# A change to a kernel

A Trainium2 kernel in Tile. Each change is traced through the code before it is run; then its result is given, and at the end why.

## The inputs

From the reference program:

~~~python
D_MODEL = 2048
BATCH = 1
SEQ = 256
DEPTH = 2
CHUNK = 64
N_MIXERS = 2
N_HEADS = 16
HEAD_DIM = D_MODEL // N_HEADS
Q_BLOCK = 128
SGU_CHUNK = 128
SGU_WIDTH = D_MODEL
SGU_GROUPS = 16
SGU_GROUP_DIM = SGU_WIDTH // SGU_GROUPS
D_FF = 4 * D_MODEL
N_FOX = (DEPTH + 1) // 2
N_SGU = DEPTH // 2
EPS = 1e-6
NEG_INF = -1e30
kernel_name = "fox_gmlp_interleaved_hybrid"
_drawn_inputs = setup_inputs
def setup_inputs(seed: int = 0) -> dict:
    key = jax.random.key(seed)
    ks = jax.random.split(key, 20)
    f32 = jnp.float32
    d_in = D_MODEL ** -0.5
    x = jax.random.normal(ks[0], (BATCH, SEQ, D_MODEL), f32)
    g_mix = 1.0 + 0.05 * jax.random.normal(ks[1], (DEPTH, D_MODEL), f32)
    g_mlp = 1.0 + 0.05 * jax.random.normal(ks[2], (DEPTH, D_MODEL), f32)
    fox_w_in = d_in * jax.random.normal(ks[3], (N_FOX, D_MODEL, 3 * D_MODEL + N_HEADS), f32)
    fox_b_f = jnp.linspace(2.0, 6.0, N_HEADS, dtype=f32)[None, :] + 0.1 * jax.random.normal(ks[4], (N_FOX, N_HEADS), f32)
    fox_g_q = 1.0 + 0.05 * jax.random.normal(ks[5], (N_FOX, HEAD_DIM), f32)
    fox_g_k = 1.0 + 0.05 * jax.random.normal(ks[6], (N_FOX, HEAD_DIM), f32)
    fox_w_out = d_in * jax.random.normal(ks[7], (N_FOX, D_MODEL, D_MODEL), f32)
    sgu_w_in = d_in * jax.random.normal(ks[8], (N_SGU, D_MODEL, 2 * SGU_WIDTH), f32)
    sgu_b_in = 0.02 * jax.random.normal(ks[9], (N_SGU, 2 * SGU_WIDTH), f32)
    sgu_g_v = 1.0 + 0.05 * jax.random.normal(ks[10], (N_SGU, SGU_GROUPS, SGU_GROUP_DIM), f32)
    sgu_w_s = 0.5 * SGU_CHUNK ** -0.5 * jax.random.normal(ks[11], (N_SGU, SGU_GROUPS, SGU_CHUNK, SGU_CHUNK), f32)
    sgu_b_s = 1.0 + 0.1 * jax.random.normal(ks[12], (N_SGU, SGU_GROUPS, SGU_CHUNK), f32)
    sgu_w_out = SGU_WIDTH ** -0.5 * jax.random.normal(ks[13], (N_SGU, SGU_WIDTH, D_MODEL), f32)
    mlp_w1 = d_in * jax.random.normal(ks[14], (DEPTH, D_MODEL, D_FF), f32)
    mlp_w2 = 0.5 * D_FF ** -0.5 * jax.random.normal(ks[15], (DEPTH, D_FF, D_MODEL), f32)
    return {"x": x, "g_mix": g_mix, "g_mlp": g_mlp,
            "fox_w_in": fox_w_in, "fox_b_f": fox_b_f, "fox_g_q": fox_g_q, "fox_g_k": fox_g_k, "fox_w_out": fox_w_out,
            "sgu_w_in": sgu_w_in, "sgu_b_in": sgu_b_in, "sgu_g_v": sgu_g_v, "sgu_w_s": sgu_w_s, "sgu_b_s": sgu_b_s, "sgu_w_out": sgu_w_out,
            "mlp_w1": mlp_w1, "mlp_w2": mlp_w2}
def setup_inputs(seed=0):
    import zlib
    import numpy as np
    out = dict(_drawn_inputs(seed))
    spreads = {}
    factors = {'fox_g_q': 3.941, 'fox_g_k': 4.481, 'sgu_b_in': 5.017, 'sgu_g_v': 6.966}
    for name, (base, spread) in spreads.items():
        noise = np.random.default_rng([zlib.crc32(name.encode()), seed]).standard_normal(out[name].shape)
        drawn = base * np.exp(spread * noise) if base else spread * noise
        out[name] = __import__('jax').numpy.asarray(drawn.astype(out[name].dtype))
    for name, factor in factors.items():
        out[name] = (out[name] * factor).astype(out[name].dtype)
    return out
~~~

## The kernel

This version passes the check below. Parts that the changes do not touch are left out, as marked.

~~~python
from contextlib import ExitStack
from itertools import chain, islice
import concourse.bass as bass
import concourse.tile as tile
from concourse import mybir
from concourse.masks import make_identity
F32 = mybir.dt.float32
F32R = mybir.dt.float32r
AF = mybir.ActivationFunctionType
ALU = mybir.AluOpType
AX = mybir.AxisListType
P = 128
D = 2048
S = 256
NT = S // P
KB = D // P
HEADS = 16
HD = D // HEADS
DFF = 4 * D
NSL = 512
GH = 4
EPS = 1e-6
NEG_INF = -1e30
C_GMIX0, C_GMLP0, C_GMIX1, C_GMLP1 = 0, 16, 32, 48
C_GQ, C_GK, C_GV, C_BU, C_BF = 64, 65, 66, 82, 98
N_PAR = 114
HALF = 1024
STAGE_BUFS = 4
SPLIT_BUFS = 4
SPLIT_AHEAD = 3
LOAD_AHEAD = SPLIT_AHEAD + STAGE_BUFS - 1
MC = 8
class Build:
# ... lines 34 to 40 stand in the diff
        self.split = {}
        self.staged = {}
    def load(self, i):
        if i >= len(self.halves) or i in self.staged or callable(self.halves[i]):
            return
        st = self.p_stage.tile([P, HALF], F32, name="w_stage")
        self.staged[i] = st
        src = self.halves[i]
        for sl in self.pieces(i):
            self.nc.sync.dma_start(out=st[:, sl], in_=src[:, sl])
    def sum_up(self, i):
        for fn in self.sums.get(i, ()):
            fn()
    def split_hi(self, i):
# ... lines 55 to 58 left out
        hi = self.p_split.tile([P, HALF], F32R, name="w_hi", bufs=SPLIT_BUFS + 1)
        self.split[i] = [hi, None]
        for sl in self.pieces(i):
            self.nc.scalar.copy(out=hi[:, sl], in_=self.staged[i][:, sl])
    def split_lo(self, i):
        if i >= len(self.halves):
            return
        st, hi = self.staged[i], self.split[i][0]
        lo = self.split[i][1] = self.p_split.tile([P, HALF], F32R, name="w_lo")
        for sl in self.pieces(i):
            self.nc.vector.tensor_tensor(out=lo[:, sl], in0=st[:, sl], in1=hi[:, sl].bitcast(F32), op=ALU.subtract)
    def pieces(self, i):
        n = 2 if i < 2 else 1
        w = HALF // n
# ... lines 73 to 105 stand in the diff
        o = getattr(self, opnd)
        ws = slice((kb % 8) * P, (kb % 8 + 1) * P)
        nc.tensor.matmul(out=acc, lhsT=hi[:, ws], rhs=o[:, kb, :, :].rearrange("p a s -> p (a s)"),
                         start=(kb == 0), stop=False)
        nc.tensor.matmul(out=acc[:, 0:S], lhsT=lo[:, ws], rhs=o[:, kb, 0, :], start=False, stop=(kb == KB - 1))
    def chunk_w(self, src, opnd, done):
        i = len(self.halves)
        self.halves += [src[:, 0:HALF], src[:, HALF:]]
        acc = []
        for h in range(2):
            def work(h=h):
                if not acc:
# ... lines 118 to 131 stand in the diff
        r = self.small.tile([P, n], F32, name=name)
        nc.vector.tensor_scalar(out=v, in0=ss, scalar1=inv, scalar2=EPS, op0=ALU.mult, op1=ALU.add)
        nc.gpsimd.tensor_tensor(out=r, in0=v, in1=self.mhalf[:, 0:n], op=ALU.pow)
        return r
    def square_sum(self, ss, t, n):
        junk = self.tmp.tile([P, 2, S], F32, name="m_a").rearrange("p a s -> p (a s)")
        self.nc.scalar.activation(out=junk, in_=self.x[:, t, n * NSL:(n + 1) * NSL], func=AF.Square,
                                  accum_out=ss[:, t, n:n + 1])
    def total_rsqrt(self, ss, key):
        tot = self.small.tile([P, NT], F32, name="tot_" + key)
        self.nc.vector.tensor_reduce(out=tot, in_=ss, axis=AX.X, op=ALU.add)
        self.r[key] = self.rsqrt(tot, NT, 1.0 / D, "r_" + key)
# ... lines 144 to 146 left out
    def put_scaled(self, src, gcol, kb):
        nc = self.nc
        g = self.par[:, gcol + kb:gcol + kb + 1]
        hi, lo = self.H[:, kb, 0, :], self.H[:, kb, 1, :]
        nc.scalar.activation(out=hi, in_=src, func=AF.Copy, scale=g)
        nc.vector.scalar_tensor_tensor(out=lo, in0=src, scalar=g, in1=hi.bitcast(F32), op0=ALU.mult, op1=ALU.subtract)
# ... lines 153 to 156 left out
    def residual(self, n, acc, scale, out=False):
        nc = self.nc
        for t in range(NT):
            w = NSL // 2 if out and n == 3 else NSL
            for a in range(0, NSL, w):
                c0 = n * NSL + a
                xs, part = self.x[:, t, c0:c0 + w], acc[t][:, a:a + w]
# ... lines 164 to 168 left out
                if out:
                    nc.sync.dma_start(out=self.out[t * P:(t + 1) * P, c0:c0 + w], in_=xs)
    def next_norm(self, n, step, gcol, key):
        nc = self.nc
        if n == 0:
            self.ss[key] = self.small.tile([P, NT, 4], F32, name="ss_" + key)
        for t in range(NT):
            self.square_sum(self.ss[key], t, n)
        def transposes():
            for i in range(2):
                ps = self.aux()
# ... lines 180 to 184 left out
                for j in range(2):
                    self.put_scaled(ps[:, j * S:(j + 1) * S], gcol, 4 * n + 2 * i + j)
            if n == 3:
                self.total_rsqrt(self.ss[key], key)
        return transposes
# ... lines 190 to 198 stand in the diff
                if u == 0:
                    last[g, w] = self.unit_x(src, "H", lambda acc, step, done=done: self.at(
# ... lines 201 to 207 stand in the diff
            self.at(s + 1, lambda g=g: self.fox_softmax(g))
            self.at(s + 5, lambda g=g: self.fox_pT(g, 0))
            self.at(s + 6, lambda g=g: self.fox_pT(g, 1))
            self.at(s + 7, lambda g=g: self.fox_av(g, 0))
            self.at(s + 8, lambda g=g: self.fox_av(g, 1))
        self.at(2, self.x_norm)
        self.at(9, self.alloc_a)
# ... lines 215 to 220 stand in the diff
        nc = self.nc
        ss = self.small.tile([P, NT, 4], F32, name="ss_mix0")
        for t in range(NT):
            nc.sync.dma_start(out=self.x[:, t, :], in_=self.ins["x"][:, t * D:(t + 1) * D])
# ... lines 225 to 229 left out
        self.at(8, stats)
    def fox_f(self):
        nc = self.nc
# ... lines 233 to 239 stand in the diff
            self.put_parts(wf, f[:, :, 0, :], f[:, :, 1, :])
            i = self.ident[0:2 * HEADS, :]
            nc.vector.tensor_tensor(out=sel, in0=i[:, 0:HEADS], in1=i[:, HEADS:2 * HEADS], op=ALU.add)
        def products():
            ps = self.aux()
            for kb in range(KB):
                nc.tensor.matmul(out=ps[0:2 * HEADS, :], lhsT=f[:, kb, :, :].rearrange("p a h -> p (a h)"),
                                 rhs=self.H[:, kb, :, :].rearrange("p a s -> p (a s)"),
                                 start=(kb == 0), stop=(kb == KB - 1))
            nc.scalar.copy(out=z, in_=ps[0:2 * HEADS, :])
        def by_token():
            ps = self.zf = self.aux()
            for t in range(NT):
                for a in range(2):
                    nc.tensor.matmul(out=ps[:, t * HEADS:(t + 1) * HEADS], lhsT=z[:, a * S + t * P:a * S + (t + 1) * P],
                                     rhs=sel, start=(a == 0), stop=(a == 1))
        self.at(self.now + 4, parts)
        self.at(self.now + 6, products)
        self.at(self.now + 8, by_token)
    def fox_f_gate(self):
        nc = self.nc
        n = NT * HEADS
        T = lambda name: self.small.tile([P, n], F32, name=name)
# ... lines 263 to 278 left out
    def fox_c(self):
# ... lines 280 to 286 left out
        self.c = self.small.tile([P, NT * HEADS], F32, name="c_tok")
        nc.vector.tensor_copy(out=self.c, in_=ps[:, 0:NT * HEADS])
        pt = self.aux()
        nc.tensor.matmul(out=pt[0:HEADS, 0:S], lhsT=l0, rhs=self.UO, start=True, stop=False)
        nc.tensor.matmul(out=pt[0:HEADS, P:S], lhsT=l1, rhs=U, start=False, stop=True)
        nct = self.att.tile([P, GH, P], F32, name="tt0").rearrange("p h s -> p (h s)")[0:HEADS, 0:S]
        nc.vector.tensor_scalar(out=nct, in0=pt[0:HEADS, 0:S], scalar1=-1.0, scalar2=None, op0=ALU.mult)
        nc.gpsimd.dma_start(out=self.c_dram, in_=nct)
    def fox_bias(self, g):
        nc = self.nc
        self.cb = self.att.tile([P, GH, S], F32, name="cb")
        rows = self.c_dram[g * GH:(g + 1) * GH, :].rearrange("h s -> (h s)").unsqueeze(0)
        nc.gpsimd.dma_start(out=self.cb.rearrange("p h s -> p (h s)"), in_=rows.broadcast_to([P, GH * S]))
    def fox_mask(self):
        nc, cb = self.nc, self.cb
        t0 = self.t0 = self.att.tile([P, GH, P], F32, name="tt0")
        tri = self.tri.unsqueeze(1).broadcast_to([P, GH, P])
        nc.gpsimd.tensor_tensor(out=t0, in0=cb[:, :, 0:P], in1=tri, op=ALU.add)
        nc.gpsimd.tensor_tensor(out=cb[:, :, P:S], in0=cb[:, :, P:S], in1=tri, op=ALU.add)
    def fox_qk(self, g, w, acc, step):
        nc = self.nc
# ... lines 308 to 314 stand in the diff
        nc.vector.tensor_tensor(out=sq, in0=q, in1=q, op=ALU.mult)
        ss = self.small.tile([P, NT * GH], F32, name="ss_qk")
        nc.vector.tensor_reduce(out=ss, in_=sq, axis=AX.X, op=ALU.add)
        r = self.rsqrt(ss, NT * GH, 1.0 / HD, "r_qk")
        qT = self.att.tile([P, GH, S], F32, name=nm + "T")
        setattr(self, nm + "T", qT)
        def norm():
            nc.vector.tensor_tensor(out=sq, in0=q, in1=r.unsqueeze(2).broadcast_to([P, NT * GH, HD]), op=ALU.mult)
        def transposes():
            for hp in range(2):
                ps = self.aux()
                for j in range(2):
                    for t in range(NT):
                        nc.tensor.transpose(out=ps[:, j * S + t * P:j * S + (t + 1) * P],
                                            in_=sq[:, t * GH + 2 * hp + j, :], identity=self.ident)
# ... lines 330 to 344 left out
    def fox_scores(self, g, hp):
        nc = self.nc
        if hp == 0:
            self.s = self.att.tile([P, GH, S + P], F32, name="scores")
        p0, p1 = self.aux(), self.aux()
# ... lines 350 to 363 left out
    def fox_softmax(self, g):
# ... lines 365 to 374 left out
        def norm():
            nc.vector.reciprocal(out=rden, in_=den)
            for t, sl in enumerate(parts):
                w = sl.stop - sl.start
                nc.vector.tensor_tensor(out=s[:, :, sl], in0=s[:, :, sl],
                                        in1=rden[:, t, :].unsqueeze(2).broadcast_to([P, GH, w]), op=ALU.mult)
        self.at(self.now + 2, norm)
    def fox_pT(self, g, hp):
        nc = self.nc
        if hp == 0:
            self.pT = self.att.tile([P, GH, S + P], F32, name="probsT")
        for h in (2 * hp, 2 * hp + 1):
            ps = self.aux()
# ... lines 388 to 391 left out
    def fox_av(self, g, hp):
        nc = self.nc
        ps = self.aux()
        for j in range(2):
            h = 2 * hp + j
            nc.tensor.matmul(out=ps[:, j * S:(j + 1) * S], lhsT=self.v[:, 0, h * HD:(h + 1) * HD],
                             rhs=self.pT[:, h, 0:S], start=True, stop=False)
            nc.tensor.matmul(out=ps[:, j * S + P:(j + 1) * S], lhsT=self.v[:, 1, h * HD:(h + 1) * HD],
                             rhs=self.pT[:, h, S:S + P], start=False, stop=True)
# ... lines 401 to 413 stand in the diff
        acc = []
        index = {}
        def run(parts, new):
            for c, h in new:
                index[c, h] = len(self.halves)
                self.halves.append(srcs[c][:, h * HALF:(h + 1) * HALF])
            def work():
                if not acc:
                    if late:
                        acc.extend(self.acc()[:, 0:S] for _ in range(2))
                    else:
                        bank = self.acc()
                        acc.extend((bank[:, 0:S], bank[:, S:2 * S], bank))
                for c, a, b in parts:
                    for kb in range(a, b):
                        hi, lo = self.split[index[c, kb // 8]]
                        ws = slice((kb % 8) * P, (kb % 8 + 1) * P)
                        xh, xl = self.H[:, kb, 0, :], self.H[:, kb, 1, :]
# ... lines 432 to 438 stand in the diff
            run([(0, 8, 12), (1, 0, 4)], [(0, 1)])
            yield
            run([(1, 4, 12)], [(1, 0)])
            yield
            run([(0, 12, 16), (1, 12, 16)], [(1, 1)])
        else:
            for c in range(2):
                for h in range(2):
# ... lines 447 to 453 stand in the diff
        rb2 = self.rb.unsqueeze(1).broadcast_to([P, 2, S])
        def done(acc):
            a = self.tmp.tile([P, 2, S], F32, name="m_a")
            if len(acc) == 3:
                nc.vector.scalar_tensor_tensor(out=a, in0=acc[2].rearrange("p (b s) -> p b s", s=S), scalar=0.0, in1=rb2,
                                               op0=ALU.max, op1=ALU.mult)
            else:
                for j in range(2):
                    nc.vector.scalar_tensor_tensor(out=a[:, j, :], in0=acc[j], scalar=0.0, in1=self.rb,
                                                   op0=ALU.max, op1=ALU.mult)
            nc.scalar.activation(out=a, in_=a, func=AF.Square)
            o = self.A[:, 8 * (c % 2):8 * (c % 2) + 8, :, :].rearrange("p (q k) a s -> p q k a s", q=2)[:, :, p, :, :]
            nc.scalar.copy(out=o[:, :, 0, :], in_=a)
            self.at(self.now + 1, lambda: self.quarters(c, p, a, o))
        return done
# ... lines 469 to 481 stand in the diff
    def token_r(self, key):
        nc = self.nc
        r = self.r[key]
        dg = self.tmp.tile([P, 2, S], F32, name="m_a")[:, 0, :]
        for t in range(NT):
            nc.vector.tensor_scalar(out=dg[:, t * P:(t + 1) * P], in0=self.ident, scalar1=r[:, t:t + 1], scalar2=None,
                                    op0=ALU.mult)
# ... lines 489 to 515 stand in the diff
                ("p6", "Q", 1, "b22", summed(1), ((1, n0, ALU.add),)),
                ("p7", "R", 0, "b11", summed(2), ((1, n1, ALU.subtract),)),
                ("p5", "Q", 2, "b12", summed(0), ((0, n1, ALU.subtract), (1, n1, ALU.subtract))),
# ... lines 519 to 567 stand in the diff
            acc = []
            for q in range(2):
                for h in range(2):
                    i = len(self.halves)
                    self.halves.append(self.w2_quad(l, c, n, q)[:, h * HALF:(h + 1) * HALF])
                    def work(i=i, q=q, h=h, acc=acc, n=n):
                        if not acc:
                            acc.extend(self.acc() for _ in range(NT))
                        hi, lo = self.split[i]
                        order = [(k, t) for k in range(2) for t in range(NT)]
                        for k, t in order:
                            b = 8 * (c % 2) + 4 * q + 2 * h + k
                            xh, xl = (self.A[:, b, a, t * P:(t + 1) * P] for a in range(2))
                            ws = slice(k * NSL, (k + 1) * NSL)
# ... lines 582 to 593 stand in the diff
                    yield
    def first(self, l, c):
        for p in range(4):
            b = (l * MC + c) * 8 + p
            yield from self.pair_w3([self.ins["w1"][b], self.ins["w1"][b + 4]], self.relu2(c, p), late=c == p == 0)
    @staticmethod
    def merge(a, na, b, nb):
        i = j = 0
        while i < na or j < nb:
            if j >= nb or (i < na and i * nb <= j * na):
                next(a)
                i += 1
            else:
                next(b)
                j += 1
# ... lines 609 to 616 stand in the diff
            self.SC = self.sp.tile([P, 2, 4, 4, 2, P], F32R, name="SC")
        self.at(s0, begin)
        self.at(s0 + 3, lambda: self.token_r(key))
        def ended(n, step):
            self.at(step + 2, self.next_norm(n, step, gcol, nkey))
        for _ in self.first(l, 0):
# ... lines 623 to 640 stand in the diff
                        lambda acc, step, n=n: self.sgu_v(n, acc, step))
        self.at(s0 + 14, lambda: self.token_r("mix1"))
        for kb in range(16):
            self.chunk_w(ins["sgu_u"][kb], "H", lambda acc, step, kb=kb: self.sgu_u(kb, acc, step))
        self.out_proj("sgu_out", C_GMLP1, "mlp1")
    def sgu_load(self):
        nc = self.nc
        self.end_mix()
        self.sg = self.mix()
        self.wsT = self.sg.tile([P, 16, P], F32, name="wsT")
        nc.sync.dma_start(out=self.wsT, in_=self.ins["sgu_ws"])
        self.mixT = self.sg.tile([P, 16, S], F32, name="mixT")
        self.at(self.now + 5, lambda: nc.vector.tensor_tensor(
            out=self.wsT, in0=self.wsT, in1=self.UO[:, 0:P].unsqueeze(1).broadcast_to([P, 16, P]), op=ALU.mult))
    def sgu_v(self, n, acc, step):
        nc = self.nc
        r = self.r["mix1"]
        bv = self.sg.tile([P, NSL], F32, name="bv")
        bs = self.sg.tile([P, 4, P], F32, name="bs")
        nc.scalar.dma_start(out=bv, in_=self.ins["sgu_bv"][n])
        nc.scalar.dma_start(out=bs, in_=self.ins["sgu_bs"][n])
        v = self.sg.tile([P, NT, 4, HD], F32, name="v_sg")
        sq = self.sg.tile([P, NT, 4, HD], F32, name="v_sq")
# ... lines 664 to 677 left out
        def mix():
            for gp in range(2):
                ps = self.aux()
                for j in range(2):
                    g = 2 * gp + j
                    for t in range(NT):
                        nc.tensor.matmul(out=ps[:, j * S + t * P:j * S + (t + 1) * P], lhsT=sq[:, t, g, :],
                                         rhs=self.wsT[:, 4 * n + g, :], start=True, stop=True)
                for j in range(2):
                    g = 2 * gp + j
                    gv = self.par[:, C_GV + 4 * n + g:C_GV + 4 * n + g + 1]
                    nc.vector.scalar_tensor_tensor(
                        out=self.mixT[:, 4 * n + g, :].rearrange("p (t s) -> p t s", t=NT),
                        in0=ps[:, j * S:(j + 1) * S].rearrange("p (t s) -> p t s", t=NT), scalar=gv,
                        in1=bs[:, g, :].unsqueeze(1).broadcast_to([P, NT, P]), op0=ALU.mult, op1=ALU.add)
# ... lines 693 to 695 left out
    def sgu_u(self, kb, acc, step):
        nc = self.nc
        part = self.tmp.tile([P, 2, S], F32, name="m_a")[:, 0, :]
        a = self.sg.tile([P, S], F32, name="u_a", bufs=3)
        nc.scalar.copy(out=part, in_=acc[:, S:2 * S])
        nc.vector.tensor_tensor(out=a, in0=acc[:, 0:S], in1=part, op=ALU.add)
        nc.vector.tensor_tensor(out=a, in0=a, in1=self.rb, op=ALU.mult)
        def gelu():
            nc.scalar.activation(out=a, in_=a, func=AF.Gelu_apprx_tanh, bias=self.par[:, C_BU + kb:C_BU + kb + 1])
        def gate():
            nc.vector.tensor_tensor(out=a, in0=a, in1=self.mixT[:, kb, :], op=ALU.mult)
        def parts():
            self.put_parts(a, self.A[:, kb, 0, :], self.A[:, kb, 1, :])
        self.at(step + 1, gelu)
        self.at(step + 2, gate)
        self.at(step + 3, parts)
    def run(self):
        tc, nc, ins = self.tc, self.nc, self.ins
        with ExitStack() as ctx:
            pool = lambda name, bufs, **kw: ctx.enter_context(tc.tile_pool(name=name, bufs=bufs, **kw))
            const = pool("const", 1)
            self.p_stage = pool("stage", STAGE_BUFS)
            self.p_split = pool("split", SPLIT_BUFS)
            self.small = pool("small", 1)
# ... lines 720 to 731 stand in the diff
            self.par = const.tile([P, N_PAR], F32, name="par")
            self.c_dram = dram.tile([HEADS, S], F32, name="c_dram")
            self.ident = const.tile([P, P], F32, name="ident")
            self.tri = const.tile([P, P], F32, name="tri")
            self.UO = const.tile([P, 2 * P], F32, name="UO")
            self.mhalf = const.tile([P, 8], F32, name="mhalf")
# ... lines 738 to 744 stand in the diff
            staged = [i for i, src in enumerate(self.halves) if not callable(src)]
            self.loads = {}
            for m, i in enumerate(staged):
                if m >= LOAD_AHEAD:
                    self.loads.setdefault(staged[m - STAGE_BUFS] - SPLIT_AHEAD + 1, []).append(i)
            with tc.manual_schedule():
                nc.scalar.dma_start(out=self.par, in_=ins["par"])
                nc.vector.memset(self.UO, 1.0)
                nc.vector.memset(self.mhalf, -0.5)
                xT = self.xT = self.p_a.tile([P, 2 * KB * S], F32, name="A")
                for i in range(KB // 2):
                    sl = slice(2 * i * S, 2 * (i + 1) * S)
                    nc.sync.dma_start(out=xT[:, sl], in_=ins["xT"][:, sl])
                    if i < STAGE_BUFS:
                        self.load(i)
                nc.scalar.copy(out=self.gq, in_=self.mhalf[:, 0:1])
                warm = self.aux()
# ... lines 762 to 769 left out
                for i in range(STAGE_BUFS, LOAD_AHEAD):
                    self.load(i)
                for i in range(SPLIT_AHEAD):
                    self.h_init(i)
                    self.split_hi(i)
                    self.split_lo(i)
# ... lines 776 to 784 stand in the diff
                        self.load(j)
                    if i + SPLIT_AHEAD < KB // 2:
                        self.h_init(i + SPLIT_AHEAD)
# ... lines 788 to 798 stand in the diff
    return v.reshape(n * 4, P, 4 * NSL)
def _w_chunks(w):
    n = w.shape[1] // P
    return w.reshape(KB, P, n, P).transpose(2, 1, 0, 3).reshape(n, P, KB * P)
def _lay_out(i):
    import numpy as np
    cols = lambda a: np.reshape(a, (-1, P)).T
    wi = i["fox_w_in"][0]
    qkv = wi[:, :3 * D].reshape(D, 3, 4, NSL).transpose(0, 2, 1, 3).reshape(D, 3 * D)
    sw, sb = i["sgu_w_in"][0], i["sgu_b_in"][0]
    par = [cols(i["g_mix"][0]), cols(i["g_mlp"][0]), cols(i["g_mix"][1]), cols(i["g_mlp"][1]),
           cols(i["fox_g_q"][0]), cols(i["fox_g_k"][0]), cols(i["sgu_g_v"][0]), cols(sb[:D]),
           np.broadcast_to(i["fox_b_f"][0], (P, HEADS))]
    x = i["x"][0]
    a = {
        "x": x.reshape(NT, P, D).transpose(1, 0, 2).reshape(P, NT * D),
        "xT": x.T.reshape(KB, P, S).transpose(1, 0, 2).reshape(P, KB * S),
        "par": np.concatenate(par, axis=1),
        "fox_in": _x_chunks(qkv),
        "fox_f": wi[:, 3 * D:].reshape(KB, P, HEADS).transpose(1, 0, 2).reshape(P, KB * HEADS),
        "fox_out": _x_chunks(i["fox_w_out"][0]),
# ... lines 820 to 829 left out
def kernel(**inputs):
# ... lines 831 to 835 left out
    arrays, ins = {}, {}
    for name, a in laid.items():
        arrays[f"in_{name}"] = a
        ins[name] = nc.dram_tensor(f"in_{name}", a.shape, mybir.dt.from_np(a.dtype), kind="ExternalInput").ap()
# ... lines 840 to 844 left out
~~~

## The check

Each version is built for the chip and then run in the instruction-level simulator with its race detector on. The run must end, and the outputs must be finite and agree with the reference within bounds. A version can fail by a data race, a semaphore race, a deadlock, NaN or inf, wrong values, a read of memory that it has not written, or a refusal by the build. The simulator fills memory that was never written with NaN and refuses most reads of bytes that still belong to an earlier tile. Tile gives a tile its slot at its first write; tiles of one tag take their slots in the order in which the code first writes them, while other ready work may be reordered; a deadlock over slots is found when the kernel is built. The race detector takes semaphore waits and drains, with what follows from them, as order. Queue order serves between TensorE's matmuls and transposes, except in the row-tile case below; on another engine it does not order a compute instruction's write after an earlier compute instruction's read, whatever the distance. It also counts as data races, when nothing orders them, two engines on one PSUM bank and 32-partition quadrant, reads included; two matmuls from different row tiles of one tiling mode into one bank and quadrant; and two Pool instructions in which different Q7 cores both read or both write the same 16 partitions, the cores being counted from each operand's start partition. A wait on an engine's compute instruction covers its earlier compute instructions. Most reads of SBUF or PSUM bytes last written under another tensor's name are refused, padding included.

## Change 1, to the kernel above

~~~diff
--- before.py
+++ after.py
@@ -34,7 +34,10 @@
     def __init__(self, tc, ins, out):
         self.tc, self.nc, self.ins, self.out = tc, tc.nc, ins, out
         self.halves = []
-        self.steps = []
+        self.seq = []
+        self.steps = 0
+        self.side = None
+        self.behind = {}
         self.sums = {}
         self.quads = {}
         self.tasks = {}
@@ -73,33 +76,55 @@
         return [slice(j * w, (j + 1) * w) for j in range(n)]
     def at(self, step, fn):
         self.tasks.setdefault(step, []).append(fn)
-    def unit_x(self, chunks, opnd, done, by_token=False):
+    def add(self, work, main=True):
+        self.seq.append((main, work))
+        if main:
+            self.steps += 1
+            if self.side:
+                self.side()
+    def beside(self, steps, start, count, end):
+        given = [0]
+        def side():
+            want = count * (self.steps - start) // (end - start)
+            while given[0] < min(want, count):
+                given[0] += 1
+                next(steps)
+            return count - given[0] or next(steps, 0)
+        self.side = side
+    def no_side(self):
+        assert self.side() == 0
+        self.side = None
+    def unit_x(self, chunks, opnd, done):
+        for _ in self.unit_steps(chunks, opnd, done):
+            pass
+        return self.steps - 1
+    def unit_steps(self, chunks, opnd, done, k_first=0):
         nc = self.nc
         acc = []
+        k0 = lambda c, h: k_first + c * 4 + h * 2
         for c, src in enumerate(chunks):
             for h in range(2):
                 i = len(self.halves)
                 self.halves.append(src[:, h * HALF:(h + 1) * HALF])
-                def work(i=i, k0=c * 4 + h * 2):
+                def work(i=i, k0=k0(c, h)):
                     if not acc:
                         acc.extend(self.acc() for _ in range(NT))
                     hi, lo = self.split[i]
                     o = getattr(self, opnd)
                     order = [(k, t) for k in range(2) for t in range(NT)]
-                    if by_token and k0 == KB - 2:
-                        order.sort(key=lambda kt: kt[1])
                     for k, t in order:
                         kb = k0 + k
                         ws = slice(k * NSL, (k + 1) * NSL)
                         xh = o[:, kb, 0, t * P:(t + 1) * P]
                         xl = o[:, kb, 1, t * P:(t + 1) * P]
-                        nc.tensor.matmul(out=acc[t], lhsT=xh, rhs=hi[:, ws], start=(kb == 0), stop=False)
+                        nc.tensor.matmul(out=acc[t], lhsT=xh, rhs=hi[:, ws], start=(kb == k_first), stop=False)
                         nc.tensor.matmul(out=acc[t], lhsT=xh, rhs=lo[:, ws], start=False, stop=False)
                         nc.tensor.matmul(out=acc[t], lhsT=xl, rhs=hi[:, ws], start=False, stop=(kb == KB - 1))
-                self.steps.append(work)
-        last = len(self.steps) - 1
+                self.add(work)
+                if k0(c, h) < KB - 2:
+                    yield
+        last = self.steps - 1
         self.at(last, lambda: done(acc, last))
-        return last
     def mm_w(self, i, acc, kb, opnd):
         nc = self.nc
         hi, lo = self.split[i]
@@ -118,14 +143,16 @@
                     acc.append(self.acc())
                 for kb in range(8 * h, 8 * h + 8):
                     self.mm_w(i + h, acc[0], kb, opnd)
-            self.steps.append(work)
-        last = len(self.steps) - 1
+            self.add(work)
+        last = self.steps - 1
         self.at(last, lambda: done(acc[0], last))
         return last
     def acc(self):
         return self.p_acc.tile([P, NSL], F32, name="acc")
     def aux(self):
         return self.p_aux.tile([P, NSL], F32, name="aux")
+    def sum_bank(self, name):
+        return self.p_sum.tile([P, NSL], F32, name=name)
     def rsqrt(self, ss, n, inv, name):
         nc = self.nc
         v = self.small.tile([P, n], F32, name=name + "_v")
@@ -190,9 +217,14 @@
     def fox(self):
         nc, ins = self.nc, self.ins
         last = {}
+        side = self.fox_out_first()
         for g in range(4):
             for w in range(3):
                 u = g * 3 + w
+                if u == 7:
+                    for p in range(4):
+                        self.at(self.steps - 3 + 2 * p, lambda p=p: self.fox_sums(p))
+                    self.beside(side, self.steps + 5, 28, 12 * KB // 2 + 4)
                 src = [ins["fox_in"][u * 4 + c] for c in range(4)]
                 done = (lambda acc, step, g=g, w=w: self.fox_qk(g, w, acc, step)) if w < 2 else (
                     lambda acc, step, g=g: self.fox_v(g, acc, step))
@@ -201,7 +233,7 @@
                         step + 3, lambda: done(acc, step + 3)))
                 else:
                     last[g, w] = self.unit_x(src, "H", done)
-            s = last[g, 1] + (8 if g == 0 else 5)
+            s = last[g, 1] + (8, 5, 5, 4)[g]
             self.at(last[g, 1] + 3, self.fox_mask)
             self.at(s, lambda g=g: self.fox_scores(g, 0))
             self.at(s + 1, lambda g=g: self.fox_scores(g, 1))
@@ -215,6 +247,25 @@
         self.at(3, self.fox_f)
         self.at(12, self.fox_f_gate)
         self.at(14, self.fox_c)
+    def fox_sums(self, p):
+        if p == 0:
+            self.SC = self.att.tile([P, 4, 4, 2, P], F32R, name="SC")
+        o = self.A[:, p:p + 5:4, :, :]
+        a = self.tmp.tile([P, 2, S], F32, name="m_a")
+        self.nc.vector.tensor_tensor(out=a, in0=o[:, :, 0, :].bitcast(F32), in1=o[:, :, 1, :].bitcast(F32), op=ALU.add)
+        s = self.tmp.tile([P, 2, S], F32, name="m_a").rearrange("p a (t s) -> p (a t) s", t=NT)
+        self.quarter_sums(a, s, self.SC[:, p, :, :, :])
+    def fox_out_first(self):
+        free = {}
+        w = self.ins["fox_out"]
+        for n in range(4):
+            def src(b, n=n):
+                q, h = int(b[1]) - 1, int(b[2]) - 1
+                return w[n * 4 + q].rearrange("p (k c) -> p k c", k=4)[:, :, h * S:(h + 1) * S]
+            yield from self.sum_unit(src, lambda q, t: (lambda k: tuple(
+                self.A[:, 4 * q + k, a, t * P:(t + 1) * P] for a in range(2))), lambda m: (lambda k: tuple(
+                    self.SC[:, k, m, a, :] for a in range(2))), (n * NSL, n * NSL + S), S, free,
+                lambda name: self.sum_bank("Q" if name == "Q" else "R"), main=False)
     def alloc_a(self):
         self.A = self.p_a.tile([P, KB, 2, S], F32R, name="A")
     def x_norm(self):
@@ -233,7 +284,7 @@
         wf = self.att.tile([P, GH, S + P], F32, name="scores").rearrange("p h s -> p (h s)")
         wf = wf[:, 0:KB * HEADS].rearrange("p (k h) -> p k h", h=HEADS)
         nc.sync.dma_start(out=wf, in_=self.ins["fox_f"].rearrange("p (k h) -> p k h", h=HEADS))
-        f = self.att.tile([P, KB, 2, HEADS], F32R, name="f_parts")
+        f = self.att.tile([P, KB, 2, HEADS], F32R, name="tt0")
         sel = self.small.tile([2 * HEADS, HEADS], F32, name="sel")
         z = self.att.tile([P, GH, S + P], F32, name="probsT").rearrange("p h s -> p (h s)")[0:2 * HEADS, 0:2 * S]
         def parts():
@@ -308,7 +359,8 @@
         r0 = self.r["mix0"]
         nm = "qk"[w]
         q = self.att.tile([P, NT * GH, HD], F32, name="qk_nat")
-        sq = self.att.tile([P, NT * GH, HD], F32, name="qk_sq")
+        sq = self.att.tile([P, GH, S + P], F32, name="scores").rearrange("p h s -> p (h s)")
+        sq = sq[:, 0:NT * GH * HD].rearrange("p (n d) -> p n d", d=HD)
         for t in range(NT):
             nc.scalar.activation(out=q[:, t * GH:(t + 1) * GH, :].rearrange("p h d -> p (h d)"), in_=acc[t],
                                  func=AF.Copy, scale=r0[:, t:t + 1])
@@ -401,13 +453,20 @@
         kb = g * GH + 2 * hp
         src = ps.rearrange("p (h s) -> p h s", s=S)
         self.put_parts(src, self.A[:, kb:kb + 2, 0, :], self.A[:, kb:kb + 2, 1, :])
-    def out_proj(self, name, gcol, key):
+    def out_proj(self, name, gcol, key, first=0):
+        units = []
         for n in range(4):
             def done(acc, step, n=n):
                 self.residual(n, acc, None)
                 tr = self.next_norm(n, step, gcol, key)
                 self.at(step + (2 if n < 3 else 1), tr)
-            self.unit_x([self.ins[name][n * 4 + c] for c in range(4)], "A", done)
+            units.append(self.unit_steps([self.ins[name][n * 4 + c] for c in range(first, 4)], "A", done, first * 4))
+        if first:
+            for u in (0, 0, 1, 1):
+                next(units[u])
+        for u in units:
+            for _ in u:
+                pass
     def pair_w3(self, srcs, done, late=False):
         nc = self.nc
         i = len(self.halves)
@@ -432,7 +491,7 @@
                         nc.tensor.matmul(out=acc[c], lhsT=hi[:, ws], rhs=xh, start=(kb == 0), stop=False)
                         nc.tensor.matmul(out=acc[c], lhsT=hi[:, ws], rhs=xl, start=False, stop=False)
                         nc.tensor.matmul(out=acc[c], lhsT=lo[:, ws], rhs=xh, start=False, stop=(kb == KB - 1))
-            self.steps.append(work)
+            self.add(work)
         if late:
             run([(0, 0, 8)], [(0, 0)])
             yield
@@ -447,7 +506,7 @@
                     run([(c, 8 * h, 8 * h + 8)], [(c, h)])
                     if (c, h) != (1, 1):
                         yield
-        self.at(len(self.steps) - 1, lambda: done(acc))
+        self.at(self.steps - 1, lambda: done(acc))
         yield
     def relu2(self, c, p):
         nc = self.nc
@@ -469,13 +528,14 @@
     def quarters(self, c, p, a, o):
         nc = self.nc
         nc.vector.tensor_tensor(out=o[:, :, 1, :], in0=a, in1=o[:, :, 0, :].bitcast(F32), op=ALU.subtract)
-        s = self.sp.tile([P, 4, P], F32, name="sums")
+        self.quarter_sums(a, self.sp.tile([P, 4, P], F32, name="sums"), self.SC[:, c % 2, p, :, :, :])
+    def quarter_sums(self, a, s, d):
+        nc = self.nc
         a11, a21, a12, a22 = a[:, 0, 0:P], a[:, 0, P:S], a[:, 1, 0:P], a[:, 1, P:S]
         nc.vector.tensor_tensor(out=s[:, 0], in0=a22, in1=a21, op=ALU.subtract)
         nc.vector.scalar_tensor_tensor(out=s[:, 1], in0=s[:, 0], scalar=-1.0, in1=a11, op0=ALU.mult, op1=ALU.subtract)
         nc.vector.tensor_tensor(out=s[:, 2], in0=a11, in1=a21, op=ALU.subtract)
         nc.vector.tensor_tensor(out=s[:, 3], in0=a12, in1=s[:, 1], op=ALU.add)
-        d = self.SC[:, c % 2, p, :, :, :]
         nc.scalar.copy(out=d[:, :, 0, :], in_=s)
         self.at(self.now + 1, lambda: nc.vector.tensor_tensor(out=d[:, :, 1, :], in0=s, in1=d[:, :, 0, :].bitcast(F32),
                                                               op=ALU.subtract))
@@ -489,27 +549,28 @@
         ps = self.aux()
         nc.tensor.matmul(out=ps[:, 0:S], lhsT=self.UO[:, P:2 * P], rhs=dg, start=True, stop=True)
         nc.scalar.copy(out=self.rb, in_=ps[:, 0:S])
-    def add_x(self, t, n, bank, op=ALU.add, out=False):
-        for a in range(0, NSL, NSL // 2 if out == 2 else NSL):
-            w = NSL // 2 if out == 2 else NSL
-            xs = self.x[:, t, n * NSL + a:n * NSL + a + w]
+    def add_x(self, t, col, width, bank, op=ALU.add, out=0):
+        w = width // max(out, 1)
+        for a in range(0, width, w):
+            xs = self.x[:, t, col + a:col + a + w]
             self.nc.vector.tensor_tensor(out=xs, in0=xs, in1=bank[:, a:a + w], op=op)
             if out:
-                self.nc.sync.dma_start(out=self.out[t * P:(t + 1) * P, n * NSL + a:n * NSL + a + w], in_=xs)
+                self.nc.sync.dma_start(out=self.out[t * P:(t + 1) * P, col + a:col + a + w], in_=xs)
     def w2_quad(self, l, c, n, q):
         return self.ins["w2"][((l * MC + c) // 2 * 4 + n) * 4 + c % 2 * 2 + q]
-    def sum_unit(self, l, c, u, out):
-        nc = self.nc
-        n0, n1 = 2 * u, 2 * u + 1
+    def mlp_unit(self, l, c, u, out):
+        return self.sum_unit(
+            lambda b: self.w2_quad(l, c, 2 * u + int(b[2]) - 1, int(b[1]) - 1),
+            lambda q, t: (lambda k: tuple(self.A[:, 8 * (c % 2) + 4 * q + k, a, t * P:(t + 1) * P] for a in range(2))),
+            lambda m: (lambda k: tuple(self.SC[:, c % 2, k, m, a, :] for a in range(2))),
+            (2 * u * NSL, (2 * u + 1) * NSL), NSL, self.free,
+            lambda name: self.sum_bank(name) if name in "QR" else self.acc(), out=out)
+    def sum_unit(self, src, blk, summed, cols, width, free, new_bank, out=False, main=True):
+        nc = self.nc
+        n0, n1 = cols
         bank, quad = {}, {}
         first, last = {}, {}
-        def blk(q, t):
-            def get(k):
-                b = 8 * (c % 2) + 4 * q + k
-                return self.A[:, b, 0, t * P:(t + 1) * P], self.A[:, b, 1, t * P:(t + 1) * P]
-            return get
-        def summed(n):
-            return lambda k: (self.SC[:, c % 2, k, n, 0, :], self.SC[:, c % 2, k, n, 1, :])
+        nk = HALF // width
         plan = (("p1", "Q", 0, "b11", blk(0, 0), ((0, n0, ALU.add),)),
                 ("p3", "C12", 0, "b22", summed(3), ((0, n1, ALU.add),)),
                 ("p2", "C11", 0, "b21", blk(1, 0), ((0, n0, ALU.add),)),
@@ -519,49 +580,52 @@
                 ("p4", "R", 1, "b21", blk(1, 1), ((1, n0, ALU.add),)))
         ends = {(0, n0, "C11"): 1, (0, n1, "Q"): 1, (1, n0, "R"): 2, (1, n1, "Q"): 1}
         for name, bname, before, b, x, adds in plan:
-            for j in range(2):
+            for j in range(4 // nk):
                 i = len(self.halves)
                 self.halves.append(lambda b=b, j=j: quad[b][:, j * HALF:(j + 1) * HALF])
                 def work(i=i, j=j, bname=bname, before=before, x=x):
                     if bname not in bank:
-                        bank[bname] = self.aux() if bname in "QR" else self.acc()
+                        bank[bname] = new_bank(bname)[:, 0:width]
                     hi, lo = self.split[i]
-                    for k in range(2):
-                        xh, xl = x(2 * j + k)
-                        ws = slice(k * NSL, (k + 1) * NSL)
+                    for k in range(nk * j, nk * j + nk):
+                        xh, xl = x(k)
+                        ws = slice((k - nk * j) * width, (k - nk * j + 1) * width)
                         for m, (s, w) in enumerate(((xh, hi), (xh, lo), (xl, hi))):
-                            nc.tensor.matmul(out=bank[bname], lhsT=s, rhs=w[:, ws], start=(before == j == k == m == 0),
-                                             stop=(j == k == 1 and m == 2), skip_group_check=True)
-                self.steps.append(work)
-                step = len(self.steps) - 1
+                            nc.tensor.matmul(out=bank[bname], lhsT=s, rhs=w[:, ws], start=(before == k == m == 0),
+                                             stop=(k == 3 and m == 2), skip_group_check=True)
+                step = len(self.seq)
                 first.setdefault(name, step)
                 last[name] = step
-                if j == 1:
+                if j == 4 // nk - 1:
                     for t, n, op in adds:
-                        self.at(step + 1, lambda t=t, n=n, op=op, bname=bname: self.add_x(
-                            t, n, bank[bname], op, out and ends.get((t, n, bname), 0)))
+                        self.behind.setdefault(step + 1, []).append(lambda t=t, n=n, op=op, bname=bname: self.add_x(
+                            t, n, width, bank[bname], op, out and ends.get((t, n, bname), 0)))
+                self.add(work, main)
                 yield
-        def load(b, n, q):
-            t = quad[b] = self.sp.tile([P, 2 * HALF], F32, name=b)
-            nc.sync.dma_start(out=t, in_=self.w2_quad(l, c, n, q))
+        def tile_of(b):
+            return quad[b].rearrange("p (k c) -> p k c", k=4) if len(src(b).shape) == 3 else quad[b]
+        def load(b):
+            quad[b] = self.sp.tile([P, 4 * width], F32, name=b)
+            nc.sync.dma_start(out=tile_of(b), in_=src(b))
         ahead = dict(b11=9, b22=9, b21=9, b12=13)
-        for b, n, q, use, free in (("b11", n0, 0, "p1", "p7"), ("b22", n1, 1, "p3", "p6"), ("b21", n0, 1, "p2", "p4"),
-                                   ("b12", n1, 0, "p2", "p5")):
-            step = max(first[use] - SPLIT_AHEAD - ahead[b], self.free.get(b, 0), 0)
-            self.quads.setdefault(step, []).append(lambda b=b, n=n, q=q: load(b, n, q))
-            self.free[b] = last[free] - SPLIT_AHEAD + 1
+        for b, use, end in (("b11", "p1", "p7"), ("b22", "p3", "p6"), ("b21", "p2", "p4"), ("b12", "p2", "p5")):
+            step = max(first[use] - SPLIT_AHEAD - ahead[b], free.get(b, 0), 0)
+            self.quads.setdefault(step, []).append(lambda b=b: load(b))
+            free[b] = last[end] - SPLIT_AHEAD + 1
             if b == "b12":
                 self.quads.setdefault(step + 3, []).append(lambda: nc.gpsimd.dma_start(
-                    out=quad["b12"], in_=self.w2_quad(l, c, n0, 0), accum_op=ALU.add))
+                    out=tile_of("b12"), in_=src("b11"), accum_op=ALU.add))
         def sums(o, x, y, op):
             return lambda: nc.vector.tensor_tensor(out=quad[o], in0=quad[x], in1=quad[y], op=op)
         def dma_sum(o, x):
             return lambda: nc.gpsimd.dma_start(out=quad[o], in_=quad[x], accum_op=ALU.add)
-        t2 = first["p6"] - 1
+        t2 = max(first["p6"] - 1, last["p3"] + 1)
+        t4 = max(t2 + 2, last["p2"] + 1)
+        t3 = max(t2, first["p7"] - 1)
+        assert t2 <= first["p6"] and t3 <= first["p7"] and t4 < first["p4"]
         self.sums.setdefault(t2, []).append(sums("b22", "b22", "b12", ALU.add))
-        self.sums.setdefault(first["p7"] - 1, []).append(sums("b11", "b22", "b11", ALU.subtract))
-        self.sums.setdefault(t2 + 2, []).append(dma_sum("b21", "b22"))
-        assert t2 > last["p3"] and t2 + 1 > last["p2"] and first["p7"] - 1 > last["p1"]
+        self.sums.setdefault(t3, []).append(sums("b11", "b22", "b11", ALU.subtract))
+        self.sums.setdefault(t4, []).append(dma_sum("b21", "b22"))
     def plain_unit(self, l, c, u, out, ended):
         nc = self.nc
         for n in (2 * u, 2 * u + 1):
@@ -582,12 +646,12 @@
                             for m, (s, w) in enumerate(((xh, hi), (xh, lo), (xl, hi))):
                                 nc.tensor.matmul(out=acc[t], lhsT=s, rhs=w[:, ws], start=(q == h == k == m == 0),
                                                  stop=(q == h == k == 1 and m == 2))
-                    self.steps.append(work)
+                    self.add(work)
                     if (q, h) == (1, 1):
-                        step = len(self.steps) - 1
+                        step = self.steps - 1
                         def done(acc=acc, n=n, step=step):
                             for t in range(NT):
-                                self.add_x(t, n, acc[t], out=out)
+                                self.add_x(t, n * NSL, NSL, acc[t], out=int(out))
                             if ended:
                                 ended(n, step)
                         self.at(step, done)
@@ -609,8 +673,8 @@
         for g in (a, b):
             assert next(g, None) is None
     def mlp(self, l, key, gcol, nkey):
-        s0 = len(self.steps)
-        self.free = dict.fromkeys(("b11", "b12", "b21", "b22"), s0 + 1)
+        s0 = self.steps
+        self.free = dict.fromkeys(("b11", "b12", "b21", "b22"), len(self.seq) + 1)
         def begin():
             self.end_mix()
             self.sp = self.mix()
@@ -623,18 +687,18 @@
             pass
         for c in range(MC):
             if c < MC - 1:
-                second = chain(self.sum_unit(l, c, 0, False), self.sum_unit(l, c, 1, False))
+                second = chain(self.mlp_unit(l, c, 0, False), self.mlp_unit(l, c, 1, False))
                 self.merge(self.first(l, c + 1), 16, second, 28)
                 continue
             out = nkey is None
-            self.merge(self.plain_unit(l, c, 0, out, None if out else ended), 8, self.sum_unit(l, c, 1, out), 14)
+            self.merge(self.plain_unit(l, c, 0, out, None if out else ended), 8, self.mlp_unit(l, c, 1, out), 14)
             if not out:
-                e = len(self.steps) - 1
+                e = self.steps - 1
                 for n in range(2, 4):
                     self.at(e - 1 + n, lambda n=n, e=e: self.at(e + 1 + n, self.next_norm(n, 0, gcol, nkey)))
     def sgu(self):
         nc, ins = self.nc, self.ins
-        s0 = len(self.steps)
+        s0 = self.steps
         self.at(s0 + 1, self.sgu_load)
         for n in range(4):
             self.unit_x([ins["sgu_v"][n * 4 + c] for c in range(4)], "H",
@@ -720,12 +784,13 @@
             self.tmp = pool("tmp", 2)
             dram = pool("dram", 1, space=bass.MemoryType.DRAM)
             self.p_acc = pool("acc", 4, space=bass.MemoryType.PSUM)
-            self.p_aux = pool("aux", 4, space=bass.MemoryType.PSUM)
+            self.p_aux = pool("aux", 2, space=bass.MemoryType.PSUM)
+            self.p_sum = pool("sum", 1, space=bass.MemoryType.PSUM)
             self.p_a = pool("a", 1)
             mix = ctx.enter_context(ExitStack())
             self.mix = lambda: mix.enter_context(tc.tile_pool(name="mix", bufs=1))
             self.end_mix = mix.close
-            self.att = self.mix()
+            self.att = self.sp = self.mix()
             self.ss, self.r = {}, {}
             self.H = const.tile([P, KB, 2, S], F32R, name="H")
             self.x = const.tile([P, NT, D], F32, name="x_res")
@@ -738,7 +803,8 @@
             self.gq = const.tile([P, 1], F32, name="gq")
             self.rb = const.tile([P, S], F32, name="rb")
             self.fox()
-            self.out_proj("fox_out", C_GMLP0, "mlp0")
+            self.out_proj("fox_out", C_GMLP0, "mlp0", 2)
+            self.no_side()
             self.mlp(0, "mlp0", C_GMIX1, "mix1")
             self.sgu()
             self.mlp(1, "mlp1", None, None)
@@ -776,9 +842,10 @@
                 nc.vector.tensor_scalar(out=self.gq, in0=self.par[:, C_GQ:C_GQ + 1], scalar1=float(HD) ** -0.5,
                                         scalar2=None, op0=ALU.mult)
                 self.split_hi(SPLIT_AHEAD)
-                i = 0
-                while i < len(self.steps) or any(s >= i for s in self.tasks):
-                    self.now = i
+                now = -1
+                for i, (main, work) in enumerate(self.seq):
+                    now += main
+                    self.now = now
                     for fn in self.quads.get(i, ()):
                         fn()
                     for j in self.loads.get(i, ()):
@@ -788,11 +855,16 @@
                     self.split_lo(i + SPLIT_AHEAD)
                     self.sum_up(i + SPLIT_AHEAD + 1)
                     self.split_hi(i + SPLIT_AHEAD + 1)
-                    if i < len(self.steps):
-                        self.steps[i]()
-                    for fn in self.tasks.get(i, ()):
+                    work()
+                    for fn in chain(self.behind.get(i, ()), self.tasks.get(now, ()) if main else ()):
                         fn()
-                    i += 1
+                for fn in self.behind.get(len(self.seq), ()):
+                    fn()
+                while any(s > now for s in self.tasks):
+                    now += 1
+                    self.now = now
+                    for fn in self.tasks.get(now, ()):
+                        fn()
 def _x_chunks(w):
     n = w.shape[1] // NSL
     v = w.reshape(4, 4, P, n, NSL).transpose(3, 0, 2, 1, 4)
~~~

### Trace

**Step 1. Inventory.**
- `__init__`: `steps` becomes a counter of main works; `seq`, `side` and `behind` are new.
- `add`/`beside`/`no_side`: side works are interleaved with main works.
- `unit_steps`: a generator with `k_first`; `by_token` is removed.
- `sum_bank`: PSUM tags "Q" and "R" in a new pool with bufs=1; `aux` goes from 4 to 2.
- `fox`: `fox_sums` tasks, `beside(side, steps+5, 28, 100)`, and scores of g=3 one step earlier.
- `fox_sums`/`fox_out_first`: att tags SC and b11..b12, plus tmp tag m_a.
- `fox_f` moves `f` to tag tt0; `fox_qk` moves `sq` to tag scores.
- `out_proj` has `first=2`; `quarters` is split; `add_x` takes column and width; `sum_unit` is generalised; the main loop walks `seq`.

**Step 2. Count of side works.** With `width` 256, `nk` is 4 and `4 // nk` is 1, so a unit has 7 works and four units have 28. `want = 28*(steps-61)//39` gives the first side work at steps=63 and the last at 100. `out_proj` ends at 96+16=112, so all are given. The final generator tail runs through `or next(steps, 0)`, so `no_side` finds 0. The rate is below one per main step, so two side works are never adjacent.

**Step 3. Index alignment.** Main code appends a half, then calls `add`, which appends to `seq` and only then calls `side`, which appends its own half and work. Half index equals seq index. `chunk_w` adds two halves at once, but only when `side` is None. Side work k stands at 60+k+ceil(39k/28): unit 0 at 63,65,68,70,72,75,77; unit 1 at 80,82,84,87,89,92,94; unit 2 at 96,99,101,104,106,108,111; unit 3 at 113,116,118,120,123,125,127.

**Step 4. Do C12, C11 and R collide in the one "R" buffer?** C12 is written at 65 and read in `behind[66]`; C11 is written at 68 and read at 69; R is written at 72, read at 73, written at 77, read at 78. In unit 3 the writes are at 116, 118, 123 and 127. Each following write comes at least two works later, after the read is issued. Q gets p1 at 63 (read 64), p6 at 70 (read 71), p5 at 75 (read 76), and the next unit's p1 at 80. No slot cycle exists.

**Step 5. Quad tiles, one buffer each.** Unit 0 has loads at 51 (b11), 53 (b22), 56 (b21), 52 (b12), with the accumulate at 55. t2=69, t3=71, t4=71; these are issued in loop passes 65, 67 and 67. Split_hi of half 70 is in pass 66 and of 72 in pass 68, so both see summed data. Split_lo(68) in pass 65 precedes the change of b21 in 67. Unit 1 loads: b11 70, b22 70, b21 75, b12 73; the last old reads are b22 in pass 67, b11 in 69, b21 in 74 and b12 in 72. Unit 1 has t2=86 and t3=t4=88, last read of b22 in pass 84, next load at 87. Unit 2 has t2=103, t3=t4=105, last b22 read in 101, reload at 104. Unit 3 has t2=119, t4=121, t3=122. The asserts hold (119<=120, 122<=123, 121<127). Each accumulate of b12 (55, 76, 93, 109) precedes its use in pass 65, 82, 99, 115.

**Step 6. Which operands do the sums use?** Group 1 has last=39, s=44, and `fox_av` at 51 and 52 writes A blocks 4..7. `fox_sums` runs at 53, 55, 57, 59, with low parts one step later, before the first side work after main step 62. `A[:, p:p+5:4]` is blocks p and p+4, as `blk(q,t)` with `4 * q + k` expects. `src` maps b12 to K quarter 0 and the second 256 columns, and the accumulated "b11" matches the former `(n0, 0)`. The tile view [P,4,256] matches the DRAM view, and 1024 columns equal HALF.

**Step 7. tmp tag m_a, two buffers.** `a` and `s` of step 53 take both. `s` is last read in the task at 54, and the next pair comes at 55. The printed users of m_a do not fall in 53..60.

**Step 8. Shared tags.** `f` in tt0 takes 16·2·16·4 = 2048 bytes, the size of tt0; it is written at 7 and read at 9, and `nct` comes at 14. `wf` in scores is read at 7; the first `sq` comes at 10. Scores of g=0 are last read at 29 (s=23), `sq` of u=3 comes at 31; for g=1 50 against 55; for g=2 74 against 79. The K-side `sq` of g=3 starts at 87 and scores start at 91. The lines that place the transposes are left out, so whether they fall by step 90 is not visible.

**Step 9. A blocks 12..15.** `fox_av` of g=3 is at 98 and 99. `out_proj` runs u0 at 96,97, u1 at 98,99, then blocks 12,13 at 100 and 14,15 at 101. All reads follow the writes in code. The accumulators hold four banks at most: u2 begins at 104, after the release of u0 at 101. `start=(kb == k_first)` opens each bank.

**Step 10. Residual order.** The last `add_x` is in `behind[128]`, which is main step 100. The first `residual` and `next_norm` come at 101, so every column of x is complete before its square sum.

**Step 11. Space.** PSUM has 4+2+1+1 = 8 banks. `fox_scores` holds two aux tiles, which fits; `zf` spans 11 to 12. The printed att pool: cb 4096, tt0 2048, qk_nat 4096, qT and kT 8192, scores and probsT 12288, v 4096 (its tile line unseen, size from its use), SC 16384, quads 16384, total 67584. The MLP pool, already fitting: SC 32768, sums 2048, quads 32768, total 67584. The peaks are equal, with other pools unchanged in SBUF.

**Step 12. MLP after the rewrite.** `start` at k=0 and `stop` at k=3 reproduce the old flags over two halves. t2, t3, t4 reduce to the old values wherever the old assert held. Column keys in `ends` match those in `adds`. `begin` runs at main step 112, seq index 140; `free` starts at 141, so no quad is taken from the closed pool. The next p1 writes Q only after both works of p4, past the read of p5.

**Step 13. Weighing.** No fault follows from the printed lines. The riskiest new access is the reuse of tag "R" by three banks per unit. It is closed by `behind.setdefault(step + 1, [])` together with the side rate below one per main step. The earlier scores of g=3 over the shared scores tag is the remaining uncertainty, since its deciding line is unseen. The forecast is that the version passes.

Verdict before the run: it passes the check (chance of passing: 80 in 100).

### Result

The version passed the check.

## Why change 1 passed

A near version deadlocked:

~~~text
DeadlockException: Deadlock detected!
Tile m_a_1563 (needed by I-1564, InstTensorTensor from kernel.py::522) is waiting for a slot of tag 'm_a' (without tag= or offset=, a tile's tag is its name) of pool 'tmp' (bufs=2); all of that tag's slots are held by m_a_1537, m_a_1561.
Tile w_stage_1637 (needed by I-1638, InstDMACopy from kernel.py::53) is waiting for a slot of tag 'w_stage' (without tag= or offset=, a tile's tag is its name) of pool 'stage' (bufs=4); all of that tag's slots are held by w_stage_1491, w_stage_1516, w_stage_1543, w_stage_1570.
If the tiles on a line above must be live at the same time, raise bufs= for their tag or give some of them another tag.
[cut]
~~~

From that version to this one (the hunks that bear on the fault; 7 others are left out):

~~~diff
--- before.py
+++ after.py
@@ -217,6 +224,6 @@
                 if u == 7:
                     for p in range(4):
-                        self.at(self.steps - 3 + p, lambda p=p: self.fox_sums(p))
-                    self.beside(side, self.steps, 28, 12 * KB // 2 - 4)
+                        self.at(self.steps - 3 + 2 * p, lambda p=p: self.fox_sums(p))
+                    self.beside(side, self.steps + 5, 28, 12 * KB // 2 + 4)
                 src = [ins["fox_in"][u * 4 + c] for c in range(4)]
                 done = (lambda acc, step, g=g, w=w: self.fox_qk(g, w, acc, step)) if w < 2 else (
~~~

The easiest place to break was tag `m_a`, with two slots. `fox_sums` takes both: `a`, then `s`. `s` stays live until the low-part read, which `quarter_sums` defers with `self.at(self.now + 1, ...)`.

The near version set `self.steps - 3 + p`, hence steps 53, 54, 55, 56. At 54 the list already held `fox_sums(1)`. The low part of p=0 was appended at run time, behind it. So the second `a` took the slot freed by the first, and the second `s` needed the slot that the first `s` kept for a read later in the code. The message fits: m_a_1537 (likely the first `s`) and m_a_1561 (likely the second `a`) hold the slots, and the tensor_tensor I-1564 waits to write m_a_1563. The `w_stage` line is likely a consequence.

`self.steps - 3 + 2 * p` gives 53, 55, 57, 59, with low parts at 54, 56, 58, 60, so each `s` is read before the next pair is written. The rule, that same-tag tiles are first written in code order and a slot frees only after its last access, comes from the stated check and the message. The other differing lines were not run apart from this one. The deadlock arose in the build.

On a chip. No chip run of this version is shown, and a pass in the simulator leaves that open.

The trace in hindsight. Step 7 decided it: `s` is last read at 54 and the next pair comes at 55, the exact spacing that the near version lacked. Recounts of the side works (63 to 127), the quad passes, the 67584 bytes in both pools and the eight PSUM banks agree.

Step 13 named tag "R" as the riskiest access, while the near failure was on `m_a`; the closure of "R" is sound. Step 8 rested on left-out lines for the g=3 transposes, step 7 on printed users of `m_a`, and step 11 on an unseen `v` tile. The pass settles that these cause no failure in the check.

To carry over. When a helper takes every slot of a tag and defers its last read by one step, check whether the next call at that step was registered earlier and so runs before the deferred read.
